# A change to a kernel

A Trainium2 kernel in Tile. Each change is traced through the code before it is run; then its result is given, and at the end why.

## The inputs

From the reference program:

~~~python
D_MODEL = 1024
BATCH = 1
SEQ = 512
DEPTH = 2
GRID_W = 64
CTX_LEN = 256
HEAD_DIM = 64
GROUP_WIDTH = D_MODEL // 4
MIX_WIDTH = 4 * GROUP_WIDTH
S5_WIDTH = GROUP_WIDTH
S5_CH = 16
S5_GROUPS = S5_WIDTH // S5_CH
S5_STATE = 64
NA_HEADS = GROUP_WIDTH // HEAD_DIM
NA_KR = 8
NA_KC = 16
GQA_Q_HEADS = GROUP_WIDTH // HEAD_DIM
GQA_KV_HEADS = max(GQA_Q_HEADS // 2, 1)
GQA_GROUP = GQA_Q_HEADS // GQA_KV_HEADS
GQA_BLOCK = 128
LRU_WIDTH = GROUP_WIDTH
LRU_BLOCKS = GROUP_WIDTH // HEAD_DIM
LRU_BLOCK_DIM = LRU_WIDTH // LRU_BLOCKS
LRU_CONV = 4
LRU_C = 8.0
D_FF = ((8 * D_MODEL // 3 + 127) // 128) * 128
FFN_RES = 0.5
ROPE_BASE = 10000.0
EPS = 1e-6
N_MOD = 9
IN_SPLITS = (S5_WIDTH,
             NA_HEADS * HEAD_DIM, NA_HEADS * HEAD_DIM, NA_HEADS * HEAD_DIM,
             GQA_Q_HEADS * HEAD_DIM, GQA_KV_HEADS * HEAD_DIM, GQA_KV_HEADS * HEAD_DIM,
             LRU_WIDTH, LRU_WIDTH)
IN_COLS = sum(IN_SPLITS)
~~~

The reference program's inputs, by name, type and shape:

~~~text
x: float32 [1, 512, 1024]
c: float32 [1, 1024]
ctx: float32 [1, 256, 1024]
c_ctx: float32 [1024]
w_ada: float32 [2, 1024, 9216]
b_ada: float32 [2, 9216]
g_ffn1: float32 [2, 1024]
w_ffn1_in: float32 [2, 1024, 5632]
w_ffn1_out: float32 [2, 2816, 1024]
g_mix: float32 [2, 1024]
w_in: float32 [2, 1024, 2048]
w_out: float32 [2, 1024, 1024]
s5_lambda_re: float32 [2, 2, 16, 64]
s5_lambda_im: float32 [2, 2, 16, 64]
s5_log_step: float32 [2, 2, 16]
s5_b_re: float32 [2, 2, 16, 64, 16]
s5_b_im: float32 [2, 2, 16, 64, 16]
s5_c_re: float32 [2, 2, 16, 16, 64]
s5_c_im: float32 [2, 2, 16, 16, 64]
s5_d: float32 [2, 256]
s5_w_glu: float32 [2, 256, 256]
na_rpb: float32 [2, 4, 15, 31]
gqa_q_norm: float32 [2, 64]
gqa_k_norm: float32 [2, 64]
lru_conv_w: float32 [2, 4, 256]
lru_conv_b: float32 [2, 256]
lru_w_a: float32 [2, 2, 4, 64, 64]
lru_b_a: float32 [2, 2, 256]
lru_w_x: float32 [2, 2, 4, 64, 64]
lru_b_x: float32 [2, 2, 256]
lru_lambda: float32 [2, 2, 256]
g_ffn2: float32 [2, 1024]
w_ffn2_in: float32 [2, 1024, 5632]
w_ffn2_out: float32 [2, 2816, 1024]
g_final: float32 [1024]
~~~

## The kernel

This version passes the check below. Parts that the changes do not touch are left out, as marked.

~~~python
import math
from contextlib import ExitStack, contextmanager
import numpy as np
import concourse.bass as bass
import concourse.tile as tile
from concourse import mybir
from concourse._compat import with_exitstack
F32 = mybir.dt.float32
F32R = mybir.dt.float32r
AF = mybir.ActivationFunctionType
ALU = mybir.AluOpType
P = 128
D = 1024
NT = D // P
TL = 512
TC = 256
TT = TL + TC
DFF = 2816
NFF = DFF // P
EPS = 1e-6
SLOTS = {"e": 8, "l": 12, "z": 5, "g": 16}
LOG2E = 1.0 / math.log(2.0)
LN2_1 = 0.693359375
LN2_2 = math.log(2.0) - LN2_1
ROUND = 12582912.0
FF = (5, 5, 4, 4, 4)
class Net:
    def __init__(self, ctx, tc, A, out):
        self.tc, self.nc, self.A, self.out = tc, tc.nc, A, out
        self.ctx = ctx
        ent = ctx.enter_context
        self.const = ent(tc.tile_pool(name="const", bufs=1))
        self.small = ent(tc.tile_pool(name="small", bufs=4))
        self.wraw = ent(tc.tile_pool(name="wraw", bufs=3))
        self.wb = ent(tc.tile_pool(name="wb", bufs=2))
        self.psb = ent(tc.tile_pool(name="psb", bufs=2, space=bass.MemoryType.PSUM))
        self.psm = ent(tc.tile_pool(name="psm", bufs=2, space=bass.MemoryType.PSUM))
        self.pool = ent(tc.tile_pool(name="p", bufs=1))
        self.dram = ent(tc.tile_pool(name="dram", bufs=1, space=bass.MemoryType.DRAM))
        self.uid = 0
    def t(self, tag, dt=F32):
        return self.pool.tile([P, TT + 2], dt, name=self.nm(tag), tag=tag, bufs=SLOTS[tag])
    def bank(self, name, tag="psm"):
        return self.psm.tile([P, 512], F32, name=self.nm(name), tag=tag)
    def nm(self, s):
        self.uid += 1
        return f"{s}_{self.uid}"
    def setup(self):
        nc, c = self.nc, self.const
        self.ident = c.tile([P, P], F32, name="ident")
        nc.scalar.dma_start(self.ident, self.A["k_ident"])
        self.ones = c.tile([P, 1], F32, name="ones")
        nc.vector.memset(self.ones, 1.0)
        self.R = c.tile([P, TT], F32, name="R")
        self.ssq = c.tile([P, TT], F32, name="ssq")
        self.mods = [c.tile([P, 72, 2], F32, name=f"mods{l}") for l in range(2)]
        self.cols = [c.tile([P, P], F32, name=f"cols{l}") for l in range(3)]
        self.cos, self.sin = (c.tile([P, TL], F32, name=x) for x in ("cos", "sin"))
        self.perm = c.tile([P, P], F32, name="perm")
        self.bones = c.tile([P, 2], F32, name="bones")
        self.row0 = {}
        n = 0
        for name, r in self.ROWS:
            self.row0[name] = n
            n += r
        self.row0["qk"] = n
        self.nrow = n + 2
        self.load_vectors(2)
        scale = self.ada_steps(0, 2, 2, tags="llllllllllllzzzz")
        raws = [[], []]
        for i, f in enumerate(scale):
            f(0)
            for j in range(6 * i, 6 * i + 6):
                if j < 12:
                    raws[j // 6].append(self.load_rows(j % 6, j // 6))
        self.load_vectors(0)
        for f in scale:
# ... lines 78 to 80 left out
        for j in range(NT):
            self.hg_tile(j, 0, None, gs, TT)
    def setup_rest(self):
        nc = self.nc
        for f in self.ada_steps(0, 0, 2, tags="l" * 16):
            f()
        for j in range(NT):
            self.hg_shift(j, 0, 0)
        self.rms_factor(TT)
        self.load_rpb()
        self.load_vectors(1)
        for t, s in ((self.cos, "k_cos"), (self.sin, "k_sin"), (self.perm, "k_perm"), (self.bones, "k_bones")):
            nc.gpsimd.dma_start(t, self.A[s])
    def load_rpb(self):
        nc = self.nc
        m = 2 * 4 * 15 * 31
        self.rpb = self.dram.tile([m + 128], F32, name="rpb")
        z = self.const.tile([1, 64], F32, name="zrow")
        nc.vector.memset(z, 0.0)
        nc.scalar.dma_start(self.rpb[0:64].unsqueeze(0), z)
        nc.scalar.dma_start(self.rpb[64 + m:128 + m].unsqueeze(0), z)
        nc.scalar.dma_start(self.rpb[64:64 + m].unsqueeze(0), self.A["na_rpb"].rearrange("l h a b -> (l h a b)").unsqueeze(0))
    ROWS = (("b_ada", 72), ("g_ffn1", 8), ("g_mix", 8), ("g_ffn2", 8), ("s5_d", 2), ("lru_conv_w", 8),
            ("lru_conv_b", 2), ("lru_b_a", 4), ("lru_b_x", 4), ("lru_lambda", 4))
    def load_vectors(self, l):
        nc, A, n = self.nc, self.A, self.nrow - 2
        pk = self.small.tile([P, P], F32, name=self.nm("pack"), tag="pack", bufs=2)
        if l < 2:
            for name, r in self.ROWS:
                src = A[name][l]
                if len(src.shape) == 2:
                    src = src.rearrange("a b -> (a b)")
                nc.gpsimd.dma_start(pk[self.row0[name]:self.row0[name] + r, :], src.rearrange("(a p) -> a p", p=P))
            for i, name in enumerate(("gqa_q_norm", "gqa_k_norm")):
                for hh in range(2):
                    nc.gpsimd.dma_start(pk[n + i:n + i + 1, hh * 64:hh * 64 + 64], A[name][l][None, :])
            nr = self.nrow
        else:
            nc.sync.dma_start(pk[0:8, :], A["c"][0].rearrange("(a p) -> a p", p=P))
            nc.sync.dma_start(pk[8:16, :], A["c_ctx"].rearrange("(a p) -> a p", p=P))
            nc.sync.dma_start(pk[16:24, :], A["g_final"].rearrange("(a p) -> a p", p=P))
            nr = 24
        ps = self.bank("pv", "pst")
        nc.tensor.transpose(ps[:, :nr], pk[:nr, :], self.ident[:nr, :nr])
        nc.vector.tensor_copy(self.cols[l][:, :nr], ps[:, :nr])
        if l == 2:
            self.s2 = self.const.tile([P, NT, 2], F32, name="s2")
            for i in range(2):
                nc.scalar.activation(self.s2[:, :, i], self.cols[2][:, 8 * i:8 * i + 8], AF.Silu)
    def col(self, l, name, i=0, n=1):
        o = self.row0[name] + i
        return self.cols[l][:, o:o + n]
    def load_rows(self, t, b):
        raw = self.t("g")
        src = self.A["x"][0, t * P:(t + 1) * P, :] if t < 4 else self.A["ctx"][0, (t - 4) * P:(t - 3) * P, :]
        self.nc.sync.dma_start(raw[:, :512], src[:, b * 512:(b + 1) * 512])
        return raw
    def transpose_rows(self, raws):
        nc = self.nc
        self.h = []
        for j in range(NT):
            ps = self.psb.tile([P, 1024], F32, name=self.nm("px"), tag="psb")
            for t in range(6):
                o = (j % 4) * P
                nc.tensor.transpose(ps[:, t * P:(t + 1) * P], raws[j // 4][t][:, o:o + P], self.ident)
            h = self.t("e")
            (nc.vector.tensor_copy if j % 2 else nc.scalar.copy)(h[:, :TT], ps[:, :TT])
            self.h.append(h)
    def park(self):
        self.hd = self.dram.tile([NT, P, TT], F32, name=self.nm("hd"))
        for j in range(NT):
            self.nc.sync.dma_start(self.hd[j], self.h[j][:, :TT])
    def unpark(self, j, nt):
        self.h[j] = self.t("e")
        self.nc.sync.dma_start(self.h[j][:, :nt], self.hd[j, :, :nt])
    def ada_steps(self, l, q0, nq, per=2, tags=None):
        nc = self.nc
        st = {}
        def load(k0):
            w = nq * 512
            m = min(per, 2048 // w)
            src = self.A["w_ada"][l, :, q0 * 512:q0 * 512 + w].rearrange("(k p) c -> p k c", p=P)
            for k in range(k0, k0 + per, m):
                if tags:
                    for i in range(k, k + m):
                        for q in range(nq):
                            st[i, q] = self.t(tags[i * nq + q])[:, :512]
                            nc.sync.dma_start(st[i, q], src[:, i, q * 512:(q + 1) * 512])
                else:
                    raw = self.wraw.tile([P, m, w], F32, name=self.nm("wa"), tag="wraw")
                    nc.sync.dma_start(raw, src[:, k:k + m, :])
                    for i in range(m):
                        for q in range(nq):
                            st[k + i, q] = raw[:, i, q * 512:(q + 1) * 512]
        def rows(k0, part=None):
            if part != 1:
                load(k0)
            if part == 0:
                return
            if k0 == 0:
                st["ps"] = self.bank("pa")
            ps = st["ps"]
            for k in range(k0, k0 + per):
                for q in range(nq):
                    nc.tensor.matmul(ps[32 * q:32 * q + 2, :], lhsT=self.s2[:, k, :], rhs=st[k, q],
                                     start=(k == 0), stop=(k == NT - 1))
            if k0 + per == NT:
                done()
        def done():
            ps, arow = st["ps"], self.t("z")[:, :512]
            nc.vector.memset(arow, 0.0)
            for q in range(nq):
                nc.scalar.copy(arow[32 * q:32 * q + 2, :], ps[32 * q:32 * q + 2, :])
            pt = self.bank("pt", "pst")
            for b in range(4):
                nc.tensor.transpose(pt[:, b * P:(b + 1) * P], arow[:, b * P:(b + 1) * P], self.ident)
            m, n, c = self.mods[l], 4 * nq, 4 * q0
            src = pt.rearrange("p (b q r) -> p q b r", b=4, q=4)[:, :nq, :, 0:2]
            bias = self.col(l, "b_ada", c, n).rearrange("p (q b) -> p q b", b=4).unsqueeze(3).to_broadcast([P, nq, 4, 2])
            nc.vector.tensor_tensor(m[:, c:c + n, :].rearrange("p (q b) r -> p q b r", b=4), src, bias, ALU.add)
        return [lambda part=None, k=k: rows(k, part) for k in range(0, NT, per)]
    def gain_scale(self, l, gname, mi):
        gs = self.small.tile([P, NT, 2], F32, name=self.nm("gs"), tag="gs", bufs=2)
        g = self.col(l, gname, 0, 8).unsqueeze(2).to_broadcast([P, NT, 2])
        self.nc.vector.scalar_tensor_tensor(gs, self.mods[l][:, 8 * mi:8 * mi + 8, :], 1.0, g, ALU.add, ALU.mult)
        return gs
    def gate(self, l, mi, f):
        gt = self.small.tile([P, NT, 2], F32, name=self.nm("gt"), tag="gt", bufs=2)
        self.nc.vector.tensor_scalar_mul(gt, self.mods[l][:, 8 * mi:8 * mi + 8, :], f)
        return gt
    def segs(self, nt):
        return ((0, TL, 0),) if nt == TL else ((0, TL, 0), (TL, TT, 1))
    def hg_shift(self, j, l, mi):
        h, lo = self.hg[j]
        sh = self.mods[l][:, 8 * mi + j, :]
        self.nc.scalar.copy(h[:, 0:2], sh)
        self.nc.vector.tensor_sub(lo[:, 0:2], sh, h[:, 0:2].bitcast(F32))
    def hg_tile(self, j, l, mi, gs, nt):
        nc = self.nc
        if j == 0:
            self.hg = []
        h, lo = self.t("g", F32R), self.t("g", F32R)
        self.hg.append((h, lo))
        if mi is not None:
            self.hg_shift(j, l, mi)
        for a, b, i in self.segs(nt):
            nc.scalar.activation(h[:, 2 + a:2 + b], self.h[j][:, a:b], AF.Copy, scale=gs[:, j, i:i + 1])
            nc.vector.scalar_tensor_tensor(lo[:, 2 + a:2 + b], self.h[j][:, a:b], gs[:, j, i:i + 1],
                                           h[:, 2 + a:2 + b].bitcast(F32), ALU.mult, ALU.subtract)
        self.sq_tile(j, nt)
    def sq_tile(self, j, nt):
        nc = self.nc
        if j == 0:
            nc.scalar.square(self.ssq[:, :nt], self.h[j][:, :nt])
        else:
            sq = self.small.tile([P, TT], F32, name=self.nm("sq"), tag="sq", bufs=2)
            nc.scalar.square(sq[:, :nt], self.h[j][:, :nt])
            nc.gpsimd.tensor_add(self.ssq[:, :nt], self.ssq[:, :nt], sq[:, :nt])
    def exp_small(self, pool, out, x):
        V, sh = self.nc.vector, list(out.shape)
        k, r, p = (pool.tile(sh, F32, name=self.nm(t), tag=t + str(sh[1]), bufs=1) for t in ("ex_k", "ex_r", "ex_p"))
        i = pool.tile(sh, mybir.dt.int32, name=self.nm("ex_i"), tag="ex_i" + str(sh[1]), bufs=1)
# ... lines 243 to 254 left out
    def rsqrt(self, r, src, scale):
        V, sh = self.nc.vector, list(r.shape)
        v, t = (self.small.tile([P, int(np.prod(sh[1:]))], F32, name=self.nm(x), tag=x + str(len(sh)), bufs=2) for x in ("rs_v", "rs_t"))
# ... lines 258 to 260 left out
        V.tensor_scalar(v, src, scale, EPS, ALU.mult, ALU.add)
        V.tensor_scalar(t.bitcast(I32), v.bitcast(I32), 1, None, ALU.logical_shift_right)
        V.tensor_scalar(r.bitcast(I32), t.bitcast(I32), -1.0, 1597463007.0, ALU.mult, ALU.add)
        for _ in range(3):
# ... lines 265 to 267 left out
    def rms_factor(self, nt):
# ... lines 269 to 273 left out
        r = self.small.tile([P, 8], F32, name=self.nm("r6"), tag="r6")
# ... lines 275 to 282 left out
    def wload(self, src, k0, kn, c0, cn=256):
        raw = self.wraw.tile([P, kn, cn], F32, name=self.nm("wr"), tag="wraw")
        self.nc.sync.dma_start(raw, src[k0 * P:(k0 + kn) * P, c0:c0 + cn].rearrange("(k p) c -> p k c", p=P))
        return raw
    def wsplit(self, raw, kn, o):
        nc = self.nc
        hi = self.wb.tile([P, 8, P], F32R, name=self.nm("wh"), tag="wh")
        lo = self.wb.tile([P, 8, P], F32R, name=self.nm("wl"), tag="wl")
        nc.scalar.copy(hi[:, :kn], raw[:, :, o:o + P])
        nc.vector.tensor_sub(lo[:, :kn], raw[:, :, o:o + P], hi[:, :kn].bitcast(F32))
        return hi, lo
    def mm(self, chunks, w, xs, kn):
        nc = self.nc
        hi, lo = w
        for k in range(kn):
            xh, xl = xs(k)
            for i, (wt, xt) in enumerate(((hi, xl), (lo, xh), (hi, xh))):
                for dst, (a, b) in chunks:
                    nc.tensor.matmul(dst, lhsT=wt[:, k, :], rhs=xt[:, a:b], start=(k == 0 and i == 0),
                                     stop=(k == kn - 1 and i == 2))
    def hgx(self, k):
        return self.hg[k]
    def in_tile(self, w, nt):
        ps = self.psb.tile([P, 1024], F32, name=self.nm("pi"), tag="psb")
        self.mm(self.in_chunks(ps, nt), w, self.hgx, NT)
        return ps
    def in_chunks(self, ps, nt):
        return (ps[:, 254:512], (0, 258)), (ps[:, 512:256 + nt], (258, nt + 2))
    def in_pair(self, wa, wb, nt, late):
        ps = [self.psb.tile([P, 1024], F32, name=self.nm("pi"), tag="psb") for _ in range(2)]
        for i in (1, 0):
            for p, w in zip(ps, (wa, wb)):
                self.mm(self.in_chunks(p, nt)[i:i + 1], w, self.hgx, NT)
            if i:
                late()
        return ps
    def ffn(self, l, w_in, w_out, gate, nt, finish, hooks=(), late=None):
        nc, tc = self.nc, self.tc
        hooks = list(hooks)
        raws = {}
        def pair(f):
            if f >= NFF:
                return
            raws[f] = (self.wload(w_in, 0, NT, f * P), self.wload(w_in, 0, NT, DFF + f * P))
        def ff_in(f):
# ... lines 328 to 336 left out
            bc = self.small.tile([P, 2], F32, name=self.nm("bc"), tag="bc")
# ... lines 338 to 348 left out
            nc.scalar.copy(uh[:, :nt], tb[:, :nt])
            nc.gpsimd.tensor_sub(ul[:, :nt], tb[:, :nt], uh[:, :nt].bitcast(F32))
            return uh, ul
        u = {0: ff_in(0)}
        f0 = 0
        for gi, fn in enumerate(FF):
            for f in range(f0, f0 + fn):
                if f + 1 < NFF:
                    u[f + 1] = ff_in(f + 1)
                if f == f0 + fn - 1:
                    raw = self.wload(w_out, f0, fn, 0)
                for hk in (hooks.pop(0) if hooks else ()):
                    hk()
            last = gi == len(FF) - 1
            if gi == 0:
                gate = gate()
            for j in range(NT):
# ... lines 366 to 368 left out
                ps = self.psb.tile([P, 1024], F32, name=self.nm("po"), tag="psb")
# ... lines 370 to 374 left out
            f0 += fn
        for hs in hooks:
            for hk in hs:
                hk()
    def residual(self, j, ps, gate, nt):
        for a, b, i in self.segs(nt):
            self.nc.vector.scalar_tensor_tensor(self.h[j][:, a:b], ps[:, a:b], gate[:, j, i:i + 1], self.h[j][:, a:b],
                                                ALU.mult, ALU.add)
    def final_tile(self, j):
        nc = self.nc
        self.sq_tile(j, TL)
        g = self.cols[2][:, 16 + j:17 + j]
        hs = self.small.tile([P, TT], F32, name=self.nm("hs"), tag="sq", bufs=2)
        nc.vector.tensor_scalar_mul(hs[:, :TL], self.h[j][:, :TL], g)
        ps = self.bank("pf", "pst")
        for i in range(4):
            nc.tensor.transpose(ps[:, i * P:(i + 1) * P], hs[:, i * P:(i + 1) * P], self.ident)
        for i in range(4):
            (nc.scalar.copy if i % 2 else nc.vector.tensor_copy)(self.tok[i][:, j * P:(j + 1) * P], ps[:, i * P:(i + 1) * P])
    def final(self):
# ... lines 395 to 398 left out
        r = self.small.tile([P, 8], F32, name=self.nm("r6"), tag="r6")
        self.rsqrt(r[:, :4], ps[:, :4], 1.0 / D)
        for i in range(4):
# ... lines 402 to 404 left out
            else:
                nc.vector.tensor_scalar_mul(t, t, r[:, i:i + 1])
            (nc.scalar if i % 2 else nc.sync).dma_start(self.out[0, i * P:(i + 1) * P, :], t)
LOG2PI = 1.0 / (2.0 * math.pi)
PI_1 = 6.28125
# ... lines 410 to 412 left out
AHEAD = 2000
GLU_AT = 8
UNITS = (3, 2)
SPLIT_AT = 6
MIX_AT = 2
class Mixer:
    def __init__(self, net, l, need_ctx):
        self.n, self.l, self.need_ctx = net, l, need_ctx
        self.nc, self.tc, self.A = net.nc, net.tc, net.A
        self.ntq = TT if need_ctx else TL
        self.Y = [None] * NT
        self.out = {}
        self.parts = {}
    def t(self, tag, dt=F32, w=TT):
        return self.n.t(tag, dt)[:, :w]
    def psb(self, name):
        return self.n.psb.tile([P, 1024], F32, name=self.n.nm(name), tag="psb")
    def small_t(self, w, tag, bufs=6):
        return self.n.small.tile([P, w], F32, name=self.n.nm(tag), tag=tag, bufs=bufs)
    def unit_t(self, tag, bufs=3):
        return self.X.tile([P, TT], F32, name=self.n.nm(tag), tag=tag, bufs=bufs)
    def run(self, w_in, w_out, gate, finish):
        n, nt = self.n, self.ntq
        self.w_in = w_in
        n.park()
        side = self.beside()
        for i, (jt, m, tag, way) in enumerate(self.TILES):
            if i % 2 == 0:
                with self.tc.high_priority(offset=AHEAD):
# ... lines 442 to 447 left out
        for _ in self.units:
            pass
        self.scratch(None)
        self.out_proj(w_out, gate, finish)
    def scratch(self, name):
        if hasattr(self, "X"):
            self.held.__exit__(None, None, None)
        if name:
            self.held = self.tc.tile_pool(name=self.n.nm(name), bufs=1, reuse_waits="tile")
            self.X = self.held.__enter__()
    TILES = ((0, 1, "e", 0), (1, 1, "e", 0), (12, 1, "e", 0), (13, 1, "e", 0), (8, 0, "e", 0), (9, 0, "e", 0),
             (10, 1, "e", 0), (11, 1, "e", 0), (14, 0, "e", 0), (15, 0, "e", 0), (2, 0, "l", -1), (3, 0, "l", -1),
             (4, 1, "l", 1), (5, 1, "l", 1), (6, 1, "l", 1), (7, 1, "l", 1))
    def beside(self):
        self.scratch("x5")
        lru, s5 = self.lru(), self.s5()
        self.units = self.attention()
        step = lambda g, k=1: lambda: [next(g) for _ in range(k)]
        side = {1: [self.s5_in], 2: [step(lru)], 3: [step(s5), step(lru)], 4: [step(s5), step(lru, 2)],
                5: [step(s5), step(lru)], 6: [step(s5), step(lru, 2)], 7: [step(s5), step(lru), self.gqa_norm],
                8: [step(s5), self.gqa_scale], 9: [step(s5), self.gqa_turn], 10: [step(s5), self.lru_gate],
                11: [step(s5), lambda: self.scratch("pp"), step(self.units)]}
        for i in range(12, 15):
            side[i] = [step(self.units, UNITS[self.l])]
        return side
    def evac(self, ps, nt, tag, way):
        n, nc = self.n, self.nc
        with self.tc.high_priority(offset=AHEAD):
            bc = n.small.tile([P, 2], F32, name=n.nm("bc"), tag="bc")
# ... lines 477 to 488 left out
    def split(self, src, nt, tag="l", slow=False):
        nc = self.nc
        hi, lo = self.t("l", F32R), self.t(tag, F32R)
        if slow:
            nc.gpsimd.tensor_scalar(hi[:, :nt], src[:, :nt], 1.0, None, ALU.mult)
        else:
            nc.scalar.copy(hi[:, :nt], src[:, :nt])
        (nc.gpsimd if slow else nc.vector).tensor_sub(lo[:, :nt], src[:, :nt], hi[:, :nt].bitcast(F32))
        return hi, lo
    def lru(self):
        n, nc, l, A = self.n, self.nc, self.l, self.A
        col = n.col
        wl = []
        for gi, w in enumerate((A["lru_w_a"], A["lru_w_x"])):
            t = self.t("l", w=512).rearrange("p (k c) -> p k c", c=P)
            nc.gpsimd.memset(t, 0.0)
            for b in range(2):
                src = bass.AP(w.tensor, w[l, 0, b].offset, [[64, 64], [8192, 4], [1, 64]])
                nc.sync.dma_start(t[64 * b:64 * b + 64, :, 64 * b:64 * b + 64], src)
            wl.append(t)
        cl = self.small_t(12, "lcl", 1)
        self.softplus_neg(cl[:, 0:4], col(l, "lru_lambda", 0, 4))
        nc.vector.tensor_scalar_mul(cl[:, 0:4], cl[:, 0:4], 0.5)
        nc.vector.tensor_scalar_mul(cl[:, 4:8], cl[:, 0:4], -1.0)
        hb = self.small_t(8, "lhb", 1)
        for gi, bn in enumerate(("lru_b_a", "lru_b_x")):
            nc.vector.tensor_scalar_mul(hb[:, 4 * gi:4 * gi + 4], col(l, bn, 0, 4), 0.5)
        self.hl = []
        for ct in range(2):
# ... lines 518 to 526 left out
            for dr in range(2):
                k = dr * 2 + ct
                r, i = [], []
                for gi, out in enumerate((r, i)):
                    o = self.t("l")
                    for a, b, _ in n.segs(TT):
# ... lines 533 to 559 left out
    def lru_gate(self):
        nc, nt = self.nc, self.ntq
        for ct in range(2):
            g, y = self.out[14 + ct], self.t("z")
            nc.scalar.activation(g[:, :nt], g[:, :nt], AF.Gelu_apprx_tanh)
            nc.gpsimd.tensor_mul(y[:, :nt], self.hl[ct][:, :nt], g[:, :nt])
            self.Y[6 + ct] = y
# ... lines 567 to 585 left out
    def scores(self, dst, q, k, a, b):
        kh, kl = k
        self.nc.tensor.matmul(dst, lhsT=q, rhs=kl[:, a:b], start=True, stop=False)
        self.nc.tensor.matmul(dst, lhsT=q, rhs=kh[:, a:b], start=False, stop=True)
    def transposed(self, dst, blocks, scalar):
        n, nc = self.n, self.nc
        ps = n.bank("pt", "pst")
        for i, blk in enumerate(blocks):
            nc.tensor.transpose(ps[:, i * P:(i + 1) * P], blk, n.ident)
        w = len(blocks) * P
        (nc.scalar.copy if scalar else nc.vector.tensor_copy)(dst, ps[:, :w])
# ... lines 597 to 616 left out
    def group(self, units, done):
# ... lines 618 to 620 left out
        for u, (score, blocks, vs) in enumerate(units):
            def first(u=u, score=score):
                if u == 0:
                    st["sm"] = self.small_t(8, "sm", 3)
                st[u] = score(st["sm"][:, u:u + 1])
            def second(u=u, blocks=blocks):
                p = st[u]
                pt = self.unit_t("PT")
                h = (blocks + 1) // 2 if blocks > 4 else blocks
                for c, b in enumerate(range(0, blocks, h)):
                    self.transposed(pt[:, b * P:(b + h) * P], [p[:, i * P:(i + 1) * P] for i in range(b, b + h)], (c + u) % 2)
                st[u] = pt
            def third(u=u, vs=vs, blocks=blocks):
                if u == 0:
                    st["o"] = self.n.bank("po")
                for i in range(blocks):
                    self.nc.tensor.matmul(st["o"][:, u * 64:u * 64 + 64], lhsT=st[u][:, i * P:(i + 1) * P], rhs=vs(i),
                                          start=(i == 0), stop=(i == blocks - 1))
                if u == m - 1:
                    done(self.normalised(st["o"], st["sm"], m))
            out.append((first, second, third))
        return out
    def normalised(self, o, sm, m):
        n, nc = self.n, self.nc
        rs = self.small_t(8, "rs", 2)
        nc.vector.reciprocal(rs[:, :m], sm[:, :m])
        yt = self.t("e", w=512)
        nc.vector.tensor_tensor(yt[:, :64 * m].rearrange("p (m c) -> p m c", c=64), o[:, :64 * m].rearrange("p (m c) -> p m c", c=64),
                                rs[:, :m].unsqueeze(2).to_broadcast([P, m, 64]), ALU.mult)
        ps = n.bank("py", "pst")
        for i in range(m // 2):
            nc.tensor.transpose(ps[:, i * P:(i + 1) * P], yt[:, i * P:(i + 1) * P], n.ident)
        return ps
    def ctx_units(self, qs, ks, vs, y):
        nc = self.nc
        units = []
        for u in range(4):
            qi, hh = u // 2, u % 2
            def score(acc, qi=qi, hh=hh):
                ps = self.psb("pc")
                self.scores(ps[:, :TC], qs(hh)[:, TL + qi * P:TL + (qi + 1) * P], ks(hh), TL, TT)
                mx = self.small_t(1, "mx")
                nc.vector.tensor_reduce(mx, ps[:, :TC], mybir.AxisListType.X, ALU.max, negate=True)
                p = self.unit_t("P")
                nc.scalar.activation(p[:, :TC], ps[:, :TC], AF.Exp, bias=mx, accum_out=acc)
                return p
            units.append((score, 2, lambda i, hh=hh: vs(i, hh)))
        return self.group(units, lambda ps: nc.scalar.copy(y()[:, TL:TT], ps[:, :TC]))
    def gqa_norm(self):
# ... lines 670 to 675 left out
        r = n.small.tile([P, 3, 6, 2], F32, name=n.nm("rq"), tag="rq", bufs=1)
        for i, (src, m) in enumerate(zip(self.gts, self.nts)):
# ... lines 678 to 696 left out
    def gqa_scale(self):
        n, nc = self.n, self.nc
        for i, (src, m) in enumerate(zip(self.gts, self.nts)):
            g = n.col(self.l, "qk", 1) if i == 2 else self.gq
            for a, b, _ in n.segs(m):
                pb = n.bank("pb", "pst")
                for o in range(a, b, P):
                    nc.tensor.matmul(pb[:, o - a:o - a + P], lhsT=self.rx[i][:, o:o + P], rhs=n.ident, start=True, stop=True)
                nc.vector.scalar_tensor_tensor(src[:, a:b], src[:, a:b], g, pb[:, :b - a], ALU.mult, ALU.mult)
    def gqa_turn(self):
        n, nc = self.n, self.nc
        for src in self.gts:
            pr = n.bank("pr", "pst")
            nc.tensor.matmul(pr, lhsT=n.perm, rhs=src[:, :TL], start=True, stop=True)
            tmp = self.t("l")
            nc.vector.tensor_mul(tmp[:, :TL], pr, n.sin)
            nc.gpsimd.tensor_mul(src[:, :TL], src[:, :TL], n.cos)
            nc.gpsimd.tensor_add(src[:, :TL], src[:, :TL], tmp[:, :TL])
    def stack_q(self, src, nt, scale=1.0, tag="g"):
        nc, out = self.nc, []
        for hh in range(2):
            a, b = 64 * hh, 64 - 64 * hh
            q = self.n.t(tag, F32R)
            nc.scalar.activation(q[a:a + 64, :nt], src[a:a + 64, :nt], AF.Copy, scale=scale)
            nc.vector.scalar_tensor_tensor(q[b:b + 64, :nt], src[a:a + 64, :nt], scale, q[a:a + 64, :nt].bitcast(F32),
                                           ALU.mult, ALU.subtract)
            out.append(q)
        return out
    def stack_k(self, src, hh, tag="g"):
        nc = self.nc
        a, b = 64 * hh, 64 - 64 * hh
        kh, kl = self.n.t(tag, F32R), self.n.t(tag, F32R)
        nc.scalar.copy(kh[a:a + 64, :TT], src[a:a + 64, :])
        nc.vector.tensor_sub(kl[a:a + 64, :TT], src[a:a + 64, :], kh[a:a + 64, :TT].bitcast(F32))
        for k in (kh, kl):
            nc.gpsimd.dma_start(k[b:b + 64, :TT], k[a:a + 64, :TT])
        return kh, kl
    def stack_ks(self, src):
        nc = self.nc
        kh, kl, kh2, kl2 = (self.n.t("g", F32R) for _ in range(4))
        nc.scalar.copy(kh[:, :TT], src)
        nc.vector.tensor_sub(kl[:, :TT], src, kh[:, :TT].bitcast(F32))
        for k, k2 in ((kh, kh2), (kl, kl2)):
            for a in (0, 64):
                nc.gpsimd.dma_start(k2[a:a + 64, :TT], k[64:128, :TT])
            nc.gpsimd.dma_start(k[64:128, :TT], k[0:64, :TT])
        return (kh, kl), (kh2, kl2)
    def gqa(self, kv):
        n, nc, nt = self.n, self.nc, self.ntq
        keep = {}
        tag = "g" if kv else "e"
        def keys():
            keep["k"] = self.stack_k(self.gts[2], kv, tag)
            self.Y[4 + kv] = self.t("l")
        def queries():
            keep["q"] = self.stack_q(self.gts[kv], nt, tag=tag)
        def v(kt, hh=0):
            return self.gv[:, kt * P + kv * 64:kt * P + kv * 64 + 64]
        units = []
        for u in range(8):
            qi, hh = u // 2, u % 2
            def score(acc, qi=qi, hh=hh):
                ps = self.psb("ps")
                for a, b, _ in n.segs(TT):
                    self.scores(ps[:, a:b], keep["q"][hh][:, qi * P:(qi + 1) * P], keep["k"], a, b)
                mx = self.small_t(1, "mx")
                nc.vector.tensor_reduce(mx, ps[:, :TT], mybir.AxisListType.X, ALU.max, negate=True)
                p = self.unit_t("P")
                nc.scalar.activation(p, ps[:, :TT], AF.Exp, bias=mx, accum_out=acc)
                return p
# ... lines 767 to 773 left out
    MV = (2, 1, 1, 0)
    def na_gather(self, head):
        nc, d = self.nc, self.n.rpb
        g = self.t("e")
        rows = g[:, :384].rearrange("(c r) x -> r c x", r=8)
        for rq in range(8):
            src = bass.AP(d.tensor, d.offset + 64 + ((self.l * 4 + head) * 15 + 7 - rq) * 31 - 16, [[1, 16], [31, 8], [1, 48]])
            nc.sync.dma_start(rows[rq].rearrange("c (k m) -> c k m", k=8), src)
        return g[:, :384].rearrange("p (k m) -> p k m", k=8)
    def na_bias(self, gs, v):
        G = self.nc.gpsimd
        bt = [self.t("e", w=512) for _ in range(2)]
        m0 = (16, 8, 0)[v]
        for hh in range(2):
            G.memset(bt[hh][:, 256:512], 0.0)
            G.tensor_add(bt[hh][:, :256].rearrange("p (m k) -> p m k", k=8), gs[hh][:, :, m0:m0 + 32].rearrange("p k m -> p m k"),
                         self.mask[:, v * 256:v * 256 + 256].rearrange("p (m k) -> p m k", k=8))
        return bt
    def na(self, ht):
        n, nc, nt = self.n, self.nc, self.ntq
        keep = {}
        offs = [64 * i for i in range(7)] + [TL, TL + P]
        def bias():
            if ht == 0:
                self.mask = self.t("e")
                nc.sync.dma_start(self.mask, self.A["k_mask"].rearrange("p v k -> p (v k)"))
            keep["gs"] = [self.na_gather(2 * ht + hh) for hh in range(2)]
        def keys():
            keep["k"] = self.stack_ks(self.out[4 + ht])
        def queries():
            keep["q"] = self.stack_q(self.out[2 + ht], nt, 0.125)
        def values():
            v = self.out[6 + ht]
            keep["v"] = [self.t("l") for _ in range(2)]
            for i in range(3):
                self.transposed(keep["v"][i // 2][:, i % 2 * 384:i % 2 * 384 + 384], [v[:, o:o + P] for o in offs[3 * i:3 * i + 3]], i % 2)
        def v_at(i, hh):
            return keep["v"][i // 6][:, i % 6 * P + 64 * hh:i % 6 * P + 64 * hh + 64]
        units = []
        for u in range(8):
            qi, hh = u // 2, u % 2
            def score(acc, qi=qi, hh=hh):
                if qi != 2 and hh == 0:
                    keep["b"] = self.na_bias(keep["gs"], self.MV[qi])
# ... lines 818 to 829 left out
        def y():
            if self.Y[2 + ht] is None:
                self.Y[2 + ht] = self.t("l")
            return self.Y[2 + ht]
        def done(ps):
            nc.scalar.copy(y()[:, :TL].rearrange("p (r c) -> p r c", r=8), by_columns(ps, -1))
# ... lines 836 to 839 left out
    def s5_in(self):
        n, nc = self.n, self.nc
        self.ud = n.dram.tile([16, 16, 8, P], F32, name=n.nm("s5u"))
        for i in range(2):
            for hf in range(2):
                usc = self.t("z", w=512)
                v = [list(x) for x in usc.ap]
                for c0, a, b in ((32, 0, TL), (0, TL, TT), (96, TL, TT)):
                    out = bass.AP(usc.tensor, usc.offset + 3 * P + c0, [v[0], [1, (b - a) // 8], [-P, 4]])
                    nc.scalar.copy(out, self.out[i][:, a:b].rearrange("p (c s) -> p c s", s=8)[:, :, 4 * hf:4 * hf + 4])
                nc.sync.dma_start(self.ud[8 * i:8 * i + 8, :, 4 - 4 * hf:8 - 4 * hf].rearrange("g h s c -> (g h) (s c)"), usc)
    def s5(self):
        n, nc, co, X = self.n, self.nc, self.n.s5c[self.l], self.X
        V, G = nc.vector, nc.gpsimd
        self.yd = n.dram.tile([16, 16, 8, 96], F32, name=n.nm("s5y"))
        nch = 96 if self.need_ctx else 64
        def x(shape, tag, bufs):
            return X.tile(shape, F32, name=n.nm(tag), tag=tag, bufs=bufs)
        def first(pr):
            g0 = 2 * pr
            U, T = x([P, 2, P], "U", 2), x([P, 2, P], "T", 2)
# ... lines 861 to 864 left out
            for d in range(2):
# ... lines 866 to 868 left out
                C, S = tab[:, 0], tab[:, 1]
# ... lines 870 to 892 left out
        def second(g0, U, T, Gs, Ws):
# ... lines 894 to 903 left out
            Y = x([P, 2, 96], "Y", 2)
# ... lines 905 to 919 left out
        n, nc, l, nt = self.n, self.nc, self.l, self.ntq
# ... lines 921 to 939 left out
    ORDER = (6, 7, 0, 1, 4, 5, 2, 3)
    def part(self, k):
        self.parts[k] = self.split(self.Y[k], self.ntq, "l" if k in (4, 5, 2) else "z", k in self.ORDER[:4])
    def out_proj(self, w_out, gate, finish):
        n, nt = self.n, self.ntq
# ... lines 945 to 961 left out
def mixed(units, more):
    for i, u in enumerate(more):
        units.insert(MIX_AT + 1 + 2 * i, u)
    return units
def rev(ap):
    (p, (st, cnt)) = [list(x) for x in ap.ap]
    return bass.AP(ap.tensor, ap.offset + (cnt - 1) * st, [p, [-st, cnt]])
def by_columns(ap, way):
    st = [list(x) for x in ap.ap]
    return bass.AP(ap.tensor, ap.offset + (504 if way < 0 else 0), [st[0], [1, 8], [8 * way, 64]])
def tables():
# ... lines 973 to 975 left out
    for nme, pos in (("r", t // 64), ("c", t % 64)):
        ang[nme] = (pos.astype(np.float32)[None, :] * f[:, None]).astype(np.float32)
    a64 = np.concatenate([ang["r"], ang["r"], ang["c"], ang["c"]])
    a = np.concatenate([a64, a64])
# ... lines 980 to 988 left out
    mask = np.zeros((P, 3, 32, 8), np.float32)
    for v, (c0, w0) in enumerate(((0, 0), (16, 8), (48, 32))):
        for g in range(16):
            cs = min(max(c0 + 15 - g - 8, 0), 48)
# ... lines 993 to 1006 left out
class S5Coef:
    def __init__(self, net, l):
        self.n, self.l = net, l
        self.nc, self.tc, self.A = net.nc, net.tc, net.A
        d = net.dram
        self.wd = d.tile([P, 16, 2, 2, P], F32, name=f"s5w{l}")
        self.tab = d.tile([P, 16, 2, 2 * NC5], F32, name=f"s5tab{l}")
        self.kk = d.tile([16, 16, 240], F32, name=f"s5k{l}")
        self.td = d.tile([P, 16, P], F32, name=f"s5td{l}")
    def steps(self):
        pool = lambda x: self.tc.tile_pool(name=self.n.nm(x), bufs=1, reuse_waits="tile")
        def first():
            self.pa, self.pw = pool("s5a"), pool("s5b")
            self.Z, self.W = self.pa.__enter__(), self.pw.__enter__()
            self.base()
        def second():
            self.tables()
            self.pw.__exit__(None, None, None)
            self.pw = pool("s5c")
            self.W = self.pw.__enter__()
        def last():
            self.toeplitz()
            self.pw.__exit__(None, None, None)
            self.pa.__exit__(None, None, None)
        st = [first, second, lambda: self.load(0)]
        for d in range(2):
            st.append(lambda d=d: self.bc(d))
            w = [lambda g=g: self.weights(g) for g in range(16 * d, 16 * d + 16, 2)]
            st += w[:5] + ([lambda: self.load(1)] if d == 0 else []) + w[5:]
        return st + [last]
    def s(self, tag, w=32):
        return self.W.tile([P, w], F32, name=self.n.nm(tag), tag=tag)
    def base(self):
        n, nc, A, l = self.n, self.nc, self.A, self.l
        V = nc.vector
        if not hasattr(n, "sgn"):
            n.sgn = n.const.tile([P, 1], F32, name="sgn")
            nc.scalar.dma_start(n.sgn, A["k_sgn"])
            n.halfpi = n.const.tile([P, 1], F32, name="halfpi")
            V.memset(n.halfpi, math.pi / 2)
        sgn = n.sgn
        lrow = self.s("lrow", 256)
        for i, src in enumerate((A["s5_lambda_re"], A["s5_lambda_im"])):
            for k in range(2):
                nc.scalar.dma_start(lrow[:32, i * P + 64 * k:i * P + 64 * k + 64], src[l].rearrange("d g p -> (d g) p"))
# ... lines 1052 to 1070 left out
        ab = self.s("ab")
        V.tensor_scalar(ab, x, -1.0, None, ALU.mult)
        V.tensor_max(ab, ab, x)
        nc.scalar.activation(self.us, x, AF.Sin)
# ... lines 1075 to 1093 left out
        self.fr, self.fi = (self.Z.tile([P, 32], F32, name=n.nm(x_), tag=x_) for x_ in ("frz", "fiz"))
        V.tensor_copy(self.fr, fr)
        V.tensor_scalar(self.fi, fi, sgn, -1.0, ALU.mult, ALU.mult)
        AR, AI = (self.Z.tile([P, 9, 32], F32, name=n.nm(x_), tag=x_) for x_ in ("AR", "AI"))
# ... lines 1098 to 1115 left out
        self.rho = n.const.tile([P, 32], F32, name=f"rho{l}")
        V.tensor_mul(self.rho, t, t)
    def load(self, d):
        n, nc, A, l = self.n, self.nc, self.A, self.l
        self.B = [self.s("B0", 256), self.s("B1", 256)]
        for i, src in enumerate((A["s5_b_re"], A["s5_b_im"])):
            s = src[l, d].rearrange("g p h -> p g h")
            for b, o in ((0, 64 * i), (1, 64 - 64 * i)):
                nc.scalar.dma_start(self.B[b][o:o + 64].rearrange("p (g h) -> p g h", h=16), s)
        if d == 0:
            dc, self.skip = self.s("dc", 16), self.W.tile([P, 16, 16], F32, name=n.nm("skip"), tag="skip")[:16]
# ... lines 1127 to 1130 left out
        for hf in range(2):
            for i, src in enumerate((A["s5_c_re"], A["s5_c_im"])):
                s = src[l, d, 8 * hf:8 * hf + 8].rearrange("g h p -> (g h) p")
                nc.scalar.dma_start(self.row[hf][:, 64 * i:64 * i + 64], s)
                nc.scalar.dma_start(self.row[hf][:, 192 - 64 * i:256 - 64 * i], s)
    def bc(self, d):
        n, nc = self.n, self.nc
        V = nc.vector
        def t(tag):
            return self.W.tile([P, 16, 16], F32, name=n.nm(tag), tag=tag)
        B = [b.rearrange("p (g h) -> p g h", h=16) for b in self.B]
# ... lines 1142 to 1155 left out
    def tables(self):
        n, nc = self.n, self.nc
        V, G = nc.vector, nc.gpsimd
        pc, ps_ = (self.W.tile([P, 7, 16], F32, name=n.nm(x), tag=x) for x in ("pwc", "pws"))
# ... lines 1160 to 1165 left out
        def square(c1, s1, c0, s0):
            V.tensor_mul(t, s0, s0)
            V.scalar_tensor_tensor(s1, s0, 2.0, c0, ALU.mult, ALU.mult)
            V.tensor_mul(c1, c0, c0)
            V.tensor_sub(c1, c1, t)
# ... lines 1171 to 1176 left out
        for g in range(0, 16, 4):
            tb = [self.W.tile([P, 4, NC5], F32, name=n.nm(x), tag=x) for x in ("tbc", "tbs", "tbt")]
            C, S, T = tb
# ... lines 1180 to 1194 left out
            N = self.W.tile([P, 4, NC5], F32, name=n.nm("tbn"), tag="tbn")
            G.tensor_scalar_mul(N, S, -1.0)
            pair = lambda z: z.rearrange("p (a b) c -> p a (b c)", b=2)
            for d in range(2):
                k = 8 * d + g // 2
                for ri in range(2):
                    dst = self.tab[64 * ri:64 * ri + 64, k:k + 2]
                    hp = slice(64 * d, 64 * d + 64)
                    nc.sync.dma_start(dst[:, :, 0, :], pair(C[hp]))
                    nc.sync.dma_start(dst[:, :, 1, :], pair((S if ri else N)[hp]))
    def weights(self, g0):
        n, nc = self.n, self.nc
        G = nc.gpsimd
# ... lines 1208 to 1211 left out
        def t(tag):
            return self.W.tile([P, 2, P], F32, name=n.nm(tag), tag=tag)
        T = t("wt")
        def powers(M, s0, step):
            v = [list(x) for x in M.ap]
            return bass.AP(M.tensor, M.offset + s0 * 32 + g0, [v[0], [1, 2], [32 * step, 8], [0, 16]])
        def combine(out, src, s0, step):
            a, b = (z[:, gl:gl + 2].unsqueeze(2).to_broadcast(sh) for z in src)
            G.tensor_mul(w4(T), powers(self.AI, s0, step), b)
            G.tensor_mul(w4(out), powers(self.AR, s0, step), a)
            G.tensor_add(out, out, T)
        W = t("ww0")
# ... lines 1224 to 1234 left out
        if g0 == 0:
            self.K = self.W.tile([P, 32, 16], F32, name=n.nm("K"), tag="K")
# ... lines 1237 to 1239 left out
        wt = self.W.tile([P, 256], F32, name=n.nm("wtr"), tag="wtr")
        nc.scalar.copy(wt, ps[:, 0:256])
        nc.vector.tensor_copy(self.K[:, g0:g0 + 2].rearrange("p g h -> p (g h)"), ps[:, 256:288])
        nc.sync.dma_start(self.wd[:, g0 // 2, 0].rearrange("p g c -> p (g c)"), wt)
        CW = t("ww1")
        combine(CW, self.CC, 1 if d == 0 else 8, 1 if d == 0 else -1)
        nc.sync.dma_start(self.wd[:, g0 // 2, 1], CW)
    def toeplitz(self):
        nc, K = self.nc, self.K
        nc.vector.tensor_add(K[0:16, 0:16], K[0:16, 0:16], K[0:16, 16:32])
        nc.vector.tensor_add(K[0:16, 0:16], K[0:16, 0:16], self.skip)
        for d in range(2):
            for s in range(d, 8):
                o = (7 + s if d == 0 else 7 - s) * 16
                nc.sync.dma_start(self.kk[:, :, o:o + 16].rearrange("g h x -> h g x"), K[16 * s:16 * s + 16, 16 * d:16 * d + 16])
        kk = self.kk
        for s in range(8):
            src = bass.AP(kk.tensor, kk.offset + 16 * s, [[240, 16], [3840, 16], [1, P]])
            nc.scalar.dma_start(self.td[16 * s:16 * s + 16], src)
def spread(hooks, steps):
    ends = [sum(FF[:i + 1]) - 1 for i in range(len(FF))]
    free = [f for f in range(NFF) if f not in ends]
    two = max(0, len(steps) - len(free))
    for i, s in enumerate(steps):
        hooks[free[i // 2 if i < 2 * two else i - two]].append(s)
@with_exitstack
def body(ctx: ExitStack, tc: tile.TileContext, A, out):
    n = Net(ctx, tc, A, out)
    n.setup()
    n.s5c = [S5Coef(n, l) for l in range(2)]
    for l in range(2):
        last = l == 1
        hooks = [[] for _ in range(NFF)]
        if l == 0:
            spread(hooks, [s for q in (4, 8, 12, 16) for s in n.ada_steps(0, q, 4 if q < 16 else 2)])
        for i, st in enumerate(n.s5c[l].steps()):
            hooks[1 + i * 20 // 23].append(st)
        st = {}
        def fin(j, l=l, key="mix", gname="g_mix", m=3, nt=TT):
            if j == 0:
                st[key] = n.gain_scale(l, gname, m + 1)
            n.hg_tile(j, l, m, st[key], nt)
        n.ffn(l, A["w_ffn1_in"][l], A["w_ffn1_out"][l], lambda: n.gate(l, 2, 0.5), TT, fin, hooks,
              None if l else n.setup_rest)
        n.rms_factor(TT)
        nt = TL if last else TT
        mx = Mixer(n, l, not last)
        mx.run(A["w_in"][l], A["w_out"][l], n.gate(l, 5, 1.0), lambda j: fin(j, l, "ffn2", "g_ffn2", 6, nt))
        n.rms_factor(nt)
        hooks = [[] for _ in range(NFF)]
        if not last:
            spread(hooks, [s for q in (0, 4, 8, 12, 16) for s in n.ada_steps(1, q, 4 if q < 16 else 2)])
        if last:
            tok = ctx.enter_context(tc.tile_pool(name="tok", bufs=1, reuse_waits="tile"))
            n.tok = [tok.tile([P, D], F32, name=f"tok{i}") for i in range(4)]
        end = n.final_tile if last else lambda j: fin(j, 1, "ffn1", "g_ffn1", 0, TT)
        n.ffn(l, A["w_ffn2_in"][l], A["w_ffn2_out"][l], lambda: n.gate(l, 8, 0.5), nt, end, hooks)
        if not last:
            n.rms_factor(TT)
    n.final()
_INS = ["x", "c", "ctx", "c_ctx", "w_ada", "b_ada", "g_ffn1", "w_ffn1_in", "w_ffn1_out", "g_mix", "w_in", "w_out",
        "s5_lambda_re", "s5_lambda_im", "s5_log_step", "s5_b_re", "s5_b_im", "s5_c_re", "s5_c_im", "s5_d", "s5_w_glu",
        "na_rpb", "gqa_q_norm", "gqa_k_norm", "lru_conv_w", "lru_conv_b", "lru_w_a", "lru_b_a", "lru_w_x", "lru_b_x",
        "lru_lambda", "g_ffn2", "w_ffn2_in", "w_ffn2_out", "g_final"]
def kernel(**inputs):
    import concourse.bacc as bacc
# ... lines 1306 to 1309 left out
    arrays, A = {}, {}
    for name, a in given.items():
        arrays[f"in_{name}_dram"] = a
        A[name] = nc.dram_tensor(f"in_{name}_dram", a.shape, mybir.dt.from_np(a.dtype), kind="ExternalInput").ap()
    out = nc.dram_tensor("out_0_dram", (1, TL, D), F32, kind="ExternalOutput").ap()
# ... lines 1315 to 1319 left out
~~~

## The check

Each version is built for the chip and then run in the instruction-level simulator with its race detector on. The run must end, and the outputs must be finite and agree with the reference within bounds. A version can fail by a data race, a semaphore race, a deadlock, NaN or inf, wrong values, a read of memory that it has not written, or a refusal by the build. The simulator fills memory that was never written with NaN and refuses most reads of bytes that still belong to an earlier tile. Tile gives a tile its slot at its first write; tiles of one tag take their slots in the order in which the code first writes them, while other ready work may be reordered; a deadlock over slots is found when the kernel is built.

## Change 1, to the kernel above

~~~diff
--- before.py
+++ after.py
@@ -90,7 +90,7 @@
         self.load_rpb()
         self.load_vectors(1)
         for t, s in ((self.cos, "k_cos"), (self.sin, "k_sin"), (self.perm, "k_perm"), (self.bones, "k_bones")):
-            nc.gpsimd.dma_start(t, self.A[s])
+            nc.sync.dma_start(t, self.A[s])
     def load_rpb(self):
         nc = self.nc
         m = 2 * 4 * 15 * 31
@@ -104,21 +104,22 @@
             ("lru_conv_b", 2), ("lru_b_a", 4), ("lru_b_x", 4), ("lru_lambda", 4))
     def load_vectors(self, l):
         nc, A, n = self.nc, self.A, self.nrow - 2
+        q = nc.sync if l else nc.gpsimd
         pk = self.small.tile([P, P], F32, name=self.nm("pack"), tag="pack", bufs=2)
         if l < 2:
             for name, r in self.ROWS:
                 src = A[name][l]
                 if len(src.shape) == 2:
                     src = src.rearrange("a b -> (a b)")
-                nc.gpsimd.dma_start(pk[self.row0[name]:self.row0[name] + r, :], src.rearrange("(a p) -> a p", p=P))
+                q.dma_start(pk[self.row0[name]:self.row0[name] + r, :], src.rearrange("(a p) -> a p", p=P))
             for i, name in enumerate(("gqa_q_norm", "gqa_k_norm")):
                 for hh in range(2):
-                    nc.gpsimd.dma_start(pk[n + i:n + i + 1, hh * 64:hh * 64 + 64], A[name][l][None, :])
+                    q.dma_start(pk[n + i:n + i + 1, hh * 64:hh * 64 + 64], A[name][l][None, :])
             nr = self.nrow
         else:
-            nc.sync.dma_start(pk[0:8, :], A["c"][0].rearrange("(a p) -> a p", p=P))
-            nc.sync.dma_start(pk[8:16, :], A["c_ctx"].rearrange("(a p) -> a p", p=P))
-            nc.sync.dma_start(pk[16:24, :], A["g_final"].rearrange("(a p) -> a p", p=P))
+            q.dma_start(pk[0:8, :], A["c"][0].rearrange("(a p) -> a p", p=P))
+            q.dma_start(pk[8:16, :], A["c_ctx"].rearrange("(a p) -> a p", p=P))
+            q.dma_start(pk[16:24, :], A["g_final"].rearrange("(a p) -> a p", p=P))
             nr = 24
         ps = self.bank("pv", "pst")
         nc.tensor.transpose(ps[:, :nr], pk[:nr, :], self.ident[:nr, :nr])
@@ -146,6 +147,7 @@
             h = self.t("e")
             (nc.vector.tensor_copy if j % 2 else nc.scalar.copy)(h[:, :TT], ps[:, :TT])
             self.h.append(h)
+            self.sq_tile(j, TT)
     def park(self):
         self.hd = self.dram.tile([NT, P, TT], F32, name=self.nm("hd"))
         for j in range(NT):
@@ -227,7 +229,8 @@
             nc.scalar.activation(h[:, 2 + a:2 + b], self.h[j][:, a:b], AF.Copy, scale=gs[:, j, i:i + 1])
             nc.vector.scalar_tensor_tensor(lo[:, 2 + a:2 + b], self.h[j][:, a:b], gs[:, j, i:i + 1],
                                            h[:, 2 + a:2 + b].bitcast(F32), ALU.mult, ALU.subtract)
-        self.sq_tile(j, nt)
+        if mi is not None:
+            self.sq_tile(j, nt)
     def sq_tile(self, j, nt):
         nc = self.nc
         if j == 0:
@@ -1256,9 +1259,9 @@
         for s in range(8):
             src = bass.AP(kk.tensor, kk.offset + 16 * s, [[240, 16], [3840, 16], [1, P]])
             nc.scalar.dma_start(self.td[16 * s:16 * s + 16], src)
-def spread(hooks, steps):
+def spread(hooks, steps, first=0):
     ends = [sum(FF[:i + 1]) - 1 for i in range(len(FF))]
-    free = [f for f in range(NFF) if f not in ends]
+    free = [f for f in range(first, NFF) if f not in ends]
     two = max(0, len(steps) - len(free))
     for i, s in enumerate(steps):
         hooks[free[i // 2 if i < 2 * two else i - two]].append(s)
@@ -1271,7 +1274,7 @@
         last = l == 1
         hooks = [[] for _ in range(NFF)]
         if l == 0:
-            spread(hooks, [s for q in (4, 8, 12, 16) for s in n.ada_steps(0, q, 4 if q < 16 else 2)])
+            spread(hooks, [s for q in (4, 8, 12, 16) for s in n.ada_steps(0, q, 4 if q < 16 else 2)], 2)
         for i, st in enumerate(n.s5c[l].steps()):
             hooks[1 + i * 20 // 23].append(st)
         st = {}
~~~

### Trace

1. The diff in order, without judgement.
 - `setup_rest`: the loads of `cos`, `sin`, `perm`, `bones` move from the gpsimd queue to the sync queue. The four const tiles are unchanged.
 - `load_vectors`: `q` is sync for l = 1 and 2, gpsimd for l = 0. It writes the `pack` tile (tag `pack`, 2 slots).
 - `transpose_rows`: adds `self.sq_tile(j, TT)` after each `h`. This writes `ssq` and, for j ≥ 1, a tile of tag `sq` (2 slots).
 - `hg_tile`: `sq_tile` runs only when `mi is not None`.
 - `spread`: new argument `first`, so `free` starts at `first`.
 - `body`: layer 0's first `spread` passes 2, which moves the hooks that fill `mods[0]`.

2. The four table loads. Do they become illegal on sync? They are plain loads into F32 const tiles with no accumulate or transpose. The dtypes of the `k_` arrays are in lines left out, apart from the mask's visible `np.float32`. The Trainium skill's DMA page ties only cast and accumulate to gpsimd. Tile orders later readers through its own semaphores, so queue order carries nothing here. No printed line shows a cast.

3. `load_vectors`. The printed calls run with l = 2, then 0, then 1. For l = 2, `q` is `nc.sync`, which is the old queue. For l = 0, it is gpsimd, also the old one. Only l = 1 changes. Its `pack` tile is the third of the tag, so with 2 slots it takes over the l = 2 slot after `nc.tensor.transpose(ps[:, :nr], pk[:nr, :], ...)` of l = 2. That transpose depends on three sync loads issued much earlier, so no cycle appears. Rows written for l < 2: 72+8+8+8+2+8+2+4+4+4 = 120, plus 2 for q/k norm, so `nrow` = 122. All 122 rows read are written, as before.

4. `sq_tile` moved to `transpose_rows`. Is `ssq` started by j = 0 before the adds? For j = 0, `self.h.append(h)` comes before the call, and `nc.scalar.square(self.ssq[:, :nt], self.h[0])` overwrites all 768 columns. For j = 1 to 7, a `sq` tile is squared and added on gpsimd, both in SBUF, so the operands are legal. `h[:, :TT]` has just been written from PSUM by scalar or vector. Eight trips give the full sum over the same `self.h` tiles that `hg_tile` would have read.

5. Does any other user lose its sum through `if mi is not None`? The `fin` calls pass m = 3, 6 and 0. The value 0 is not None, so the last case still squares. Only `self.hg_tile(j, 0, None, gs, TT)` in `setup` skips it, and that is the case `transpose_rows` now covers. The call of `transpose_rows` is in lines left out (78 to 80 of `setup`); nothing printed contradicts it. `setup_rest` then reads `ssq` in `rms_factor(TT)`. This hunk holds as far as it is printed.

6. `spread` with first = 2, counted by hand. FF = (5, 5, 4, 4, 4), so `ends` = 4, 9, 13, 17, 21. Formerly `free` = 0,1,2,3,5,6,7,8,10,11,12,14,15,16,18,19,20, which is 17 places. Each `ada_steps` list has range(0, 8, 2) = 4 steps; four values of q give 16. Formerly `two` = 0, so steps 0 to 3 went to f = 0, 1, 2, 3.
 Now `free` = 2,3,5,6,7,8,10,11,12,14,15,16,18,19,20, which is 15 places, and `two` = 1.
 - i = 0 and 1: `i // 2` = 0, so f = 2.
 - i = 2: free[1] = 3.
 - i = 3: free[2] = 5.
 - i = 8 (a middle step): free[7] = 11.
 - i = 15: free[14] = 20.
 No index leaves the list.

7. What does step i = 3 carry? The first list is `ada_steps(0, 4, 4)`, with k0 = 0, 2, 4, 6. Only at `if k0 + per == NT: done()` is the result evacuated, so k0 = 6, i = 3. `done` writes `m[:, c:c + n, :]` with c = 16 and n = 16: `mods[0]` columns 16 to 31. That write now sits in hooks[5].

8. Who reads columns 16 to 31 first? `body` passes `lambda: n.gate(l, 2, 0.5)`, which reads `self.mods[l][:, 8 * mi:8 * mi + 8, :]`, columns 16 to 23. In `ffn` the call is `if gi == 0: gate = gate()`, after `for f in range(f0, f0 + fn)` with f0 = 0 and fn = 5. Each trip runs one `hooks.pop(0)`, so hooks[0] to hooks[4] have been traced when `gate()` is called. hooks[5] is traced in group gi = 1. In the old placement step 3 stood at f = 3 and came before `gate()`; it now comes after.

9. Could another line write columns 16 to 23 earlier? `setup` uses `ada_steps(0, 2, 2)`: c = 8, n = 8, columns 8 to 15. `setup_rest` uses `ada_steps(0, 0, 2)`: columns 0 to 7. The next list, q = 8, writes 32 to 47. The S5 hooks added by `hooks[1 + i * 20 // 23].append(st)` do not touch `mods` in any printed line, and `mods` has no printed memset.

10. Could the scheduler repair the order? Tile takes dependencies from program order. The gate's read precedes the only write, so that write becomes a write after read and must wait for the gate. Reordering cannot place it ahead. The read is therefore certain to see unwritten bytes on every schedule, with no race involved.

11. What do those bytes hold? `mods0` is its own tile in the `const` pool with bufs = 1, opened for the whole kernel, so no earlier tile owned the slot. Never-written memory holds NaN, so the stale-owner refusal does not apply. `tensor_scalar_mul(gt, ..., 0.5)` gives NaN in all 16 values per partition, and `residual` multiplies by `gate[:, j, i:i + 1]`, so `self.h` would become NaN. The calls of `residual` in `ffn` are left out, but the gate tile alone already holds NaN.

12. Remaining place: the second `spread` in `body` keeps first = 0, with 20 steps on 17 places. It fills `mods[1]`, which layer 1 reads later, and is unchanged.

13. Weighing. The queue moves and the moved squares close. The hook shift does not: the done step for `mods[0]` columns 16 to 31 lands at f = 5, after `gate()` has read 16 to 23. This is certain. It is at root a read before the first write, and on memory filled with NaN it is expected to show as NaN on the way to the residual; a report worded as an unwritten read is the nearest alternative. The forecast is failure by NaN.

Verdict before the run: it produces NaN or inf (chance of passing: 3 in 100).

### Result

The version read memory that it had not written, or went out of bounds.

~~~text
RuntimeError: Attempt to read data for sbuf tensor mods0_84 (id: 10) accessed memory that's uninitialized
~~~

## Trying a fix

Steps 7 to 11 found this fault: the unwritten `mods0_84` of the message is the `mods[0]` tile there, read by `gate()` before its `done`. A repair must bring all four first steps before `gate()`; doubling them onto f = 2 and 3 keeps the later start.

~~~diff
--- before.py
+++ after.py
@@ -1263,5 +1263,5 @@
     ends = [sum(FF[:i + 1]) - 1 for i in range(len(FF))]
     free = [f for f in range(first, NFF) if f not in ends]
-    two = max(0, len(steps) - len(free))
+    two = max(first, len(steps) - len(free))
     for i, s in enumerate(steps):
         hooks[free[i // 2 if i < 2 * two else i - two]].append(s)
~~~

With `two` = 2, steps 0 and 1 stand at f = 2, steps 2 and 3 at f = 3, and step 15 at free[13] = 19; columns 16 to 31 are written before `gate()`. Calls with first = 0 stay as they were. The new risk is four `wraw` tiles per hook on 3 slots beside the weight loads, but the 20-step spread already doubles steps that way, so a deadlock looks unlikely. Chance of passing: 90 in 100.

The patched version passed the check.

The run confirms that the kernel with the patch passes; it was not run on a chip. The patch cures the fault: the write now stands in the hook of f = 3, before the gate's read, which follows the trip f = 4. The start at f = 2 stays, while f = 20 gets no step from this spread. Tying `two` to `first` serves here but is no general guard: with first = 3, the fourth step would land at f = 5 again.

## Why change 1 failed

The rule is program order: a write traced after a read becomes a write that waits for that read, so it cannot supply the bytes. Before the change, the fourth step stood at f = 3, inside group 0, which protected the gate. The message does not name the reading instruction; of the printed reads of `mods[0]`, only the gate's was traced before the write of its columns. A chip would use whatever bytes lay there as gates, so it would be harmed too (not run).

The trace in hindsight. The place and cause were found, but the trace named NaN as the first failure, and the run reported an uninitialized read. Steps 7 and 8 decided it, and they hold.

Step 13 is false in its forecast: "The forecast is failure by NaN". The simulator stopped at the read, before any NaN was reported; the step did name that report as the nearest alternative. Step 11 rightly excluded an earlier tile's bytes, but its words that the gate tile "already holds NaN" are false for this run: the read was refused.

Steps 2 and 5 leaned on left-out lines for the tables' dtypes and the call of `transpose_rows`. The patched version passed with the queue moves and the moved squares in place, though no run tested either alone.

To carry over. When a change delays hooks that fill a table, recount in which hook the last step (the one that writes) lands, and check that it is traced before the first line that reads those columns.
